# A change to a kernel

A Trainium2 kernel in raw Bass. Each change is traced through the code before it is run; then its result is given, and at the end why.

## The inputs

From the reference program:

~~~python
D_MODEL = 2048
BATCH = 1
SEQ = 256
DEPTH = 1
PLE_DIM = 256
EPS = 1e-6
CONV_CH = D_MODEL // 4
CONV_WIDTH = 31
GLA_HEADS = 4
GLA_DV = D_MODEL // 16
GLA_DK = GLA_DV // 2
GLA_GATE_RANK = 16
GLA_TAU = 16.0
GLA_CHUNK = 64
MOBA_HEADS = 8
MOBA_HD = D_MODEL // 16
MOBA_BLOCK = 256
MOBA_TOPK = 3
MOBA_Q_CHUNK = 64
N_BRANCH = 3
FFN_DIM = ((8 * D_MODEL // 3 + 255) // 256) * 256
FFN_CONV_WIDTH = 3
IN_SIZES = (2 * CONV_CH,
            GLA_HEADS * GLA_DK,
            GLA_HEADS * GLA_DK,
            GLA_HEADS * GLA_DV,
            GLA_HEADS * GLA_DV,
            GLA_GATE_RANK,
            MOBA_HEADS * MOBA_HD,
            MOBA_HEADS * MOBA_HD,
            MOBA_HEADS * MOBA_HD)
IN_COLS = sum(IN_SIZES)
kernel_name = "hybrid_conformer_gla_moba_block"
_drawn_inputs = setup_inputs
def setup_inputs(seed: int = 0) -> dict:
    key = jax.random.key(seed)
    ks = jax.random.split(key, 32)
    L, D, F = DEPTH, D_MODEL, FFN_DIM
    def w(k, shape, fan_in):
        return jax.random.normal(k, shape, jnp.float32) * (fan_in ** -0.5)
    def gain(k, shape):
        return 1.0 + 0.05 * jax.random.normal(k, shape, jnp.float32)
    def bias(k, shape):
        return 0.01 * jax.random.normal(k, shape, jnp.float32)
    return {
        "x": jax.random.normal(ks[0], (BATCH, SEQ, D), jnp.float32),
        "p": jax.random.normal(ks[1], (DEPTH, BATCH, SEQ, PLE_DIM), jnp.float32),
        "norm_mix_g": gain(ks[2], (L, D)),
        "w_in": w(ks[3], (L, D, IN_COLS), D),
        "conv_w": w(ks[4], (L, CONV_WIDTH, CONV_CH), CONV_WIDTH),
        "conv_b": bias(ks[5], (L, CONV_CH)),
        "conv_ln_g": gain(ks[6], (L, CONV_CH)),
        "conv_ln_b": bias(ks[7], (L, CONV_CH)),
        "w_conv_out": w(ks[8], (L, CONV_CH, D), CONV_CH),
        "gla_w_a2": w(ks[9], (L, GLA_GATE_RANK, GLA_HEADS * GLA_DK), GLA_GATE_RANK),
        "gla_b_a": bias(ks[10], (L, GLA_HEADS * GLA_DK)),
        "gla_norm_g": gain(ks[11], (L, GLA_DV)),
        "w_gla_out": w(ks[12], (L, GLA_HEADS * GLA_DV, D), GLA_HEADS * GLA_DV),
        "moba_q_norm_g": gain(ks[13], (L, MOBA_HD)),
        "moba_k_norm_g": gain(ks[14], (L, MOBA_HD)),
        "w_moba_out": w(ks[15], (L, MOBA_HEADS * MOBA_HD, D), MOBA_HEADS * MOBA_HD),
        "w_gate": w(ks[16], (L, D, N_BRANCH * D), D),
        "b_gate": bias(ks[17], (L, N_BRANCH * D)),
        "w_out": w(ks[18], (L, D, D), D),
        "norm_ffn_g": gain(ks[19], (L, D)),
        "w_up": w(ks[20], (L, D, 2 * F), D),
        "ffn_conv_w": w(ks[21], (L, FFN_CONV_WIDTH, 2 * F), FFN_CONV_WIDTH),
        "w_down": w(ks[22], (L, F, D), F),
        "norm_ple_g": gain(ks[23], (L, D)),
        "w_ple_gate": w(ks[24], (L, D, D), D),
        "w_ple": w(ks[25], (L, PLE_DIM, D), PLE_DIM),
    }
def setup_inputs(seed=0):
    import zlib
    import numpy as np
    out = dict(_drawn_inputs(seed))
    spreads = {}
    factors = {'conv_b': 8.0,
     'conv_ln_g': 3.001,
     'conv_ln_b': 27.555,
     'gla_b_a': 22.222,
     'gla_norm_g': 3.374,
     'moba_q_norm_g': 8.0,
     'moba_k_norm_g': 8.0,
     'b_gate': 8.0,
     'norm_ple_g': 26.56}
    for name, (base, spread) in spreads.items():
        noise = np.random.default_rng([zlib.crc32(name.encode()), seed]).standard_normal(out[name].shape)
        drawn = base * np.exp(spread * noise) if base else spread * noise
        out[name] = __import__('jax').numpy.asarray(drawn.astype(out[name].dtype))
    for name, factor in factors.items():
        out[name] = (out[name] * factor).astype(out[name].dtype)
    return out
~~~

## The kernel

This version passes the check below. Parts that the changes do not touch are left out, as marked.

~~~python
import numpy as np
import concourse.bass as bass
from concourse import mybir
F32 = mybir.dt.float32
F32R = mybir.dt.float32r
ALU = mybir.AluOpType
ACT = mybir.ActivationFunctionType
AX_X = mybir.AxisListType.X
P = 128
D = 2048
S = 256
TT = S // P
# ... lines 13 to 22 left out
RING = 4
W = 512
CH = 1024
QD = 4
C_VAL, C_GATE, C_QK, C_GV, C_GR, C_GA, C_MQ, C_MK, C_MV = 0, 512, 1024, 1536, 2048, 2560, 2576, 3600, 4624
GROUPS = []
def _plan():
    c = 0
    for name, count, chunks in (("val", 1, 8), ("gate", 1, 8), ("qk", 1, 8), ("alow", 1, 2),
                                ("gv", 1, 8), ("gr", 1, 8), ("mq", 1, 8), ("mk", 1, 8),
                                ("mq2", 1, 8), ("mk2", 1, 8), ("mv", 2, 8), ("yA", 4, 2),
                                ("gA", 4, 8), ("yB", 4, 2), ("gB", 4, 8), ("yC", 4, 4),
# ... lines 35 to 39 left out
UP1 = _plan()
PAIRS1, PAIRS2 = 6, 5
K1, K2 = PAIRS1 * QD, PAIRS2 * QD
DOWN1 = UP1 + 16 * PAIRS1
UP2 = DOWN1 + 4 * K1 // 2
DOWN2 = UP2 + 16 * PAIRS2
# ... lines 46 to 53 left out
FIRST = {(name, g): c0 for name, g, c0, _ in GROUPS}
# ... lines 55 to 57 left out
DECAY_CHUNKS = range(FIRST["alow", 0], LAST["alow", 0] + 1)
# ... lines 59 to 64 left out
MOBA = FIRST["yB", 0] - 4
# ... lines 66 to 71 left out
U_F = U_X1 + 4
U_X2 = U_F + PAIRS1 + PAIRS2
# ... lines 74 to 77 left out
class Down:
    def __init__(self, c0, steps, sevens, eights, unit0, stationaries, before):
        self.c0, self.steps, self.sevens = c0, steps, sevens
        self.size = 2 * steps
        self.unit0 = unit0
        self.made = stationaries
        self.g0 = before.g0 + 2 if before else 0
        self.t0 = before.t0 + sum(len(s) for s in before.sevens) if before else 0
# ... lines 86 to 101 left out
    def number(self, g, s):
        return self.t0 + sum(len(v) for v in self.sevens[:g]) + self.sevens[g].index(s)
    def through(self, g):
        return self.t0 + sum(len(v) for v in self.sevens[:g + 1])
FIRST_DOWN = Down(DOWN1, K1 // 2, ((4, 6, 8, 10), (3, 5, 7, 9)), ((0, 2, 4, 6, 8, 9, 10, 11),) * 2, U_F, 3, None)
SECOND_DOWN = Down(DOWN2, K2 // 2, ((4, 6, 8), (5, 7)), ((0, 2, 4, 6, 7, 8, 9), (0, 2, 4, 5, 6, 7, 8, 9)), U_F + PAIRS1, 4, FIRST_DOWN)
FORM_BLOCKS = 12
SEVEN_STEPS = SECOND_DOWN.through(1)
def trunk(nc, x, p, norm_mix_g, w_in, conv_w, conv_b, conv_ln_g, conv_ln_b, w_conv_out,
          gla_w_a2, gla_b_a, gla_norm_g, w_gla_out, moba_q_norm_g, moba_k_norm_g, w_moba_out,
          w_gate, b_gate, w_out, norm_ffn_g, w_up, ffn_conv_w, w_down,
# ... lines 113 to 123 left out
    raw = new("raw", [P, RING, CH])
    w_hi = new("w_hi", [P, RING, CH], F32R)
    w_lo = new("w_lo", [P, RING, CH], F32R)
# ... lines 127 to 200 left out
    t_sum = ar("t_sum", [P, 3, W], 0)
# ... lines 202 to 216 left out
    def sem(name):
        return nc.alloc_semaphore(name)
    chunk_landed = [sem(f"chunk_landed{i}") for i in range(RING)]
    chunk_high, chunk_split, chunk_used = sem("chunk_high"), sem("chunk_split"), sem("chunk_used")
    taken = [sem("taken0"), sem("taken1")]
    unit_full, unit_high, unit_split = sem("unit_full"), sem("unit_high"), sem("unit_split")
# ... lines 223 to 230 left out
        sem(n) for n in ("gain_turned", "gain_ready", "par_turned", "par_ready"))
    ssq_ready = sem("ssq_ready")
    xq_turned = sem("xq_turned")
    rx_ready = sem("rx_ready")
    glu_ready, glu_turned, glu_taken = sem("glu_ready"), sem("glu_turned"), sem("glu_taken")
    gqk_turned, gqk_ready = sem("gqk_turned"), sem("gqk_ready")
    gr_ready = sem("gr_ready")
    rs_spread, decay_bias_landed = sem("rs_spread"), sem("decay_bias_landed")
    act_step, dve_step, pool_step = sem("act_step"), sem("dve_step"), sem("pool_step")
    alow_copied = sem("alow_copied")
    la_sums, la_abs, la_exp, la_ready = sem("la_sums"), sem("la_abs"), sem("la_exp"), sem("la_ready")
    bc_sums, bc_ready = sem("bc_sums"), sem("bc_ready")
    conv_ready, mean_sums, xc_ready, xcsq_ready, var_sums, yh_ready, ytanh_ready = (
        sem(n) for n in ("conv_ready", "mean_sums", "xc_ready", "xcsq_ready", "var_sums", "yh_ready", "ytanh_ready"))
    xcsq_folded = sem("xcsq_folded")
    norm_sums, k_scaled, qk_turned, qk_taken = (sem(n) for n in ("norm_sums", "k_scaled", "qk_turned", "qk_taken"))
    exps_wanted, exps_ready, level_ready, level_sums, att_ready = (
        sem(n) for n in ("exps_wanted", "exps_ready", "level_ready", "level_sums", "att_ready"))
    gla_o, gla_osq, gla_r, gla_squares, gla_turned = (
        sem(n) for n in ("gla_o", "gla_osq", "gla_r", "gla_squares", "gla_turned"))
    sc_sums, sc_ready, sc_exp, pr_ready, pr_turned, pT_ready, pv_sums = (
        sem(n) for n in ("sc_sums", "sc_ready", "sc_exp", "pr_ready", "pr_turned", "pT_ready", "pv_sums"))
    gate_ready, gate_merged = sem("gate_ready"), sem("gate_merged")
    bias_landed = [sem("bias_landed0"), sem("bias_landed1")]
    m_turned = sem("m_turned")
    p_turned = sem("p_turned")
    x_turned = sem("x_turned")
    tap_ready, cg_ready, tg_ready = sem("tap_ready"), sem("cg_ready"), sem("tg_ready")
    r2_ready, pg_ready, out_ready = sem("r2_ready"), sem("pg_ready"), sem("out_ready")
# ... lines 260 to 270 stand in the diff
        return u + 1 - U_A
    def unit_dst(u):
        if u == U_A:
            return a_hi[:], a_lo[:], 4
        if u == U_B:
            return o_hi[:], o_lo[:], 4
        if u < U_P:
            return c_hi[:, u - U_C:u - U_C + 1, :], c_lo[:, u - U_C:u - U_C + 1, :], 1
        if u == U_P:
            return p_hi[:], p_lo[:], 2
        if u < U_X1:
            k = 4 * (u - U_M)
            return m_hi[:, k:k + 4, :], m_lo[:, k:k + 4, :], 4
        raise AssertionError(u)
    def decay_chunk(c):
        j = c - FIRST["alow", 0]
        return wa_both[:, 8 * j:8 * j + 8, :, :], raw[:, c % RING, :].rearrange("p (k n) -> p k n", k=8)[:, :, 0:GLA_RANK]
    def tokens(a):
        return a[:].rearrange("p (t j) s -> p t (j s)", t=TT)
    def turned(g):
        return (fa if g % 2 == 0 else fb)[:].rearrange("p b (j s) -> p (b j) s", j=2)
    def input_slot(k):
        e = k // 2
        return turned(e)[:, 2 * (k % 2) + (e // 2) % 2, :]
    def wait_taken(eng, n):
        eng.wait_ge(taken[n % 2], n // 2 + 1)
    NG_UP1 = N_STRAIGHT
    NG_DOWN1 = NG_UP1 + 2 * PAIRS1
    NG_UP2 = NG_DOWN1 + 4
    NG_DOWN2 = NG_UP2 + 2 * PAIRS2
# ... lines 301 to 308 left out
    X_HALF = 3 * (SECOND_DOWN.g0 + 2) + 1
    def ple_turned(g):
        return acc[0] if g == 1 else turned(g)
    def seven_steps():
        for st, kt0 in ((FIRST_DOWN, 0), (SECOND_DOWN, K1)):
            for g in range(2):
                for s in st.sevens[g]:
                    c = st.c0 + g * st.size + 2 * s
                    row, col = (kt0 + 2 * st.pair_of[g, s]) * P, 2 * g * W
                    yield st.number(g, s), c, row, col
# ... lines 319 to 321 left out
    def _(sp):
        def chunk(c, src, k, i=None, step=0):
            if i is not None:
                sp.wait_ge(chunk_split, i * step + (c - RING + 1))
            elif c >= RING:
                sp.wait_ge(chunk_split, c - RING + 1)
            sp.dma_start(raw[:, c % RING, :].rearrange("p (k n) -> p k n", k=k),
                         src.rearrange("(k p) n -> p k n", p=P)).then_inc(chunk_landed[c % RING], 16)
# ... lines 330 to 332 left out
        for name, g, c0, n in GROUPS:
            if name == "gate":
                sp.dma_start(bias[:, 0, 0:S], gla_b_a[0].unsqueeze(0).broadcast_to([P, S])).then_inc(decay_bias_landed, 16)
            if name == "gB" and g == 1:
                sp.wait_ge(chunk_used, FIRST["gB", 0])
                sp.dma_start(ptok[:], p[0, 0].rearrange("(t p) n -> p t n", p=P)).then_inc(p_landed, 16)
            if name in ("gA", "gB", "gC"):
                k = 4 * "ABC".index(name[1]) + g
                if k >= 2:
                    wait_taken(sp, NUMBER["g" + "ABC"[(k - 2) // 4], (k - 2) % 4])
                sp.dma_start(bias[:, k % 2, :], b_gate[0, k * W:(k + 1) * W].unsqueeze(0).broadcast_to([P, W])).then_inc(bias_landed[k % 2], 16)
            for j in range(n):
                c = c0 + j
                if c == 0:
                    first = raw[:, 0, :].rearrange("p (k n) -> p k n", k=2)
                    for k in range(2):
                        rows_k = slice(k * P, (k + 1) * P)
                        sp.dma_start(xtok[:, :, rows_k], x[0, :, rows_k].rearrange("(t p) n -> p t n", p=P)).then_inc((first_x, x_landed[0])[k], 16)
                        sp.dma_start(first[:, k, :], wi[rows_k, C_VAL:C_VAL + W]).then_inc((first_landed, chunk_landed[0])[k], 16)
                    continue
                if c < START:
                    k = slice(2 * c * P, 2 * c * P + 2 * P)
                    sp.dma_start(xtok[:, :, k], x[0, :, k].rearrange("(t p) n -> p t n", p=P)).then_inc(x_landed[c], 16)
                if name in cols:
                    chunk(c, wi[j * 256:(j + 1) * 256, cols[name]:cols[name] + W], 2)
                elif name == "alow":
                    chunk(c, wi[j * 1024:(j + 1) * 1024, C_GA:C_GA + P], 8)
                elif name == "mv":
                    chunk(c, wi[j * 256:(j + 1) * 256, C_MV + g * W:C_MV + (g + 1) * W], 2)
                elif name in ("gA", "gB", "gC"):
                    col = "ABC".index(name[1]) * D + g * W
                    chunk(c, wg[j * 256:(j + 1) * 256, col:col + W], 2)
                else:
                    w = {"yA": w_conv_out, "yB": w_gla_out, "yC": w_moba_out, "wout": w_out, "ple": w_ple}[name][0]
                    chunk(c, w[j * 256:(j + 1) * 256, g * W:(g + 1) * W], 2)
        def up(c0, pairs, pair0):
            with sp.Fori(0, pairs) as i:
                for part in range(2):
                    for j in range(8):
# ... lines 372 to 377 stand in the diff
                c, row, col = st.c0 + k, (kt0 + 2 * st.pair_of[g, s]) * P, (2 * g + side) * W
                if side and st.is_seven(k):
# ... lines 380 to 391 stand in the diff
        down(FIRST_DOWN, 0)
        up(UP2, PAIRS2, PAIRS1)
        down(SECOND_DOWN, K1)
        for g in range(4):
            for j in range(8):
                chunk(GATE_AT[g] + j, w_ple_gate[0][j * 256:(j + 1) * 256, g * W:(g + 1) * W], 2)
            if g >= 2:
                chunk(GATE_AT[g] + 8, w_ple[0][:, g * W:(g + 1) * W], 2)
        for g in range(4):
            for t in range(TT):
                if t == 0 or g == 3:
                    sp.wait_ge(out_ready, g + t + 1)
                sp.dma_start(out[0, t * P:(t + 1) * P, g * W:(g + 1) * W], fin[:, g, t, :]).then_inc(out_landed[g % 2], 16)
        for s in range(2):
            sp.wait_ge(out_landed[s], 16 * 2 * TT)
    @block.gpsimd
    def _(pool):
        nc.gpsimd.memset(ones[:], 1.0).then_inc(pool_step, 1)
        nc.gpsimd.memset(small[:, 15:16], -0.5).then_inc(pool_step, 1)
        pool.wait_ge(pool_step, 2)
        nc.gpsimd.affine_select(out=ident[:], in_=ones[:], compare_op=ALU.is_equal, fill=0.0, base=0,
                                pattern=[[-1, P]], channel_multiplier=1).then_inc(consts, 1)
        def rsqrt(n, cols, at=0):
            pool.wait_ge(ms_ready, n)
            nc.gpsimd.tensor_tensor(ms[:, at:at + cols], ms[:, at:at + cols], small[:, 15:16].to_broadcast([P, cols]),
                                    ALU.pow).then_inc(rs_ready, 1)
        n = 2
# ... lines 419 to 425 left out
        pool.wait_ge(chunk_used, 2)
# ... lines 427 to 434 left out
        n += 1
        pool.wait_ge(pool_step, n)
        blocks = tri[:].rearrange("p (b n) -> p b n", n=GLA_CHUNK)
        nc.gpsimd.affine_select(out=blocks, in_=blocks, compare_op=ALU.is_ge, fill=0.0, base=0,
                                pattern=[[-GLA_CHUNK, P // GLA_CHUNK], [0, GLA_CHUNK]],
                                channel_multiplier=1).then_inc(pool_step, 1)
        n += 1
        pool.wait_ge(pool_step, n)
        nc.gpsimd.affine_select(out=tri[:], in_=tri[:], compare_op=ALU.is_ge, fill=0.0, base=0,
                                pattern=[[1, P]], channel_multiplier=-1).then_inc(pool_step, 1)
        n += 1
        nc.gpsimd.memset(masks[:], 1.0).then_inc(pool_step, 1)
        n += 1
        for i in range(7):
            half = 1 << i
            v = masks[:, i, :].rearrange("p (b l) -> p b l", l=half)
            pool.wait_ge(pool_step, n)
            nc.gpsimd.affine_select(out=v, in_=v, compare_op=ALU.is_ge, fill=0.0, base=0,
                                    pattern=[[-2 * half, P // (2 * half)], [0, half]],
                                    channel_multiplier=1).then_inc(pool_step, 1)
            n += 1
            pool.wait_ge(pool_step, n)
            nc.gpsimd.affine_select(out=v, in_=v, compare_op=ALU.is_ge, fill=0.0, base=half - 1,
                                    pattern=[[2 * half, P // (2 * half)], [0, half]],
                                    channel_multiplier=-1).then_inc(pool_step if i < 6 else consts, 1)
            n += 1
# ... lines 461 to 478 stand in the diff
            nc.tensor.matmul(dst, stat_hi, mov_hi, start=first, stop=False, skip_group_check=True)
            nc.tensor.matmul(dst, stat_hi, mov_lo, start=False, stop=False, skip_group_check=True)
            return nc.tensor.matmul(dst, stat_lo, mov_hi, start=False, stop=last, skip_group_check=True)
        def wide_chunk(c, part, kt, first, last, low_first, i, step):
            pe.wait_ge(chunk_split, i * step + (c + 1))
            tiles = [(k, j, slice(k * W + j * P, k * W + (j + 1) * P)) for k in range(2) for j in range(QD)]
            def joined():
                for k, j, w in tiles:
                    mm = nc.tensor.matmul(wide[part][:, j, :], w_hi[:, c % RING, w], h_both[:, kt + k, :, :].rearrange("p h s -> p (h s)"),
                                          start=first and k == 0, stop=last and low_first and k == 1, skip_group_check=True)
                return mm
            def low():
                for k, j, w in tiles:
                    mm = nc.tensor.matmul(wide[part][:, j, S:2 * S], w_lo[:, c % RING, w], h_hi[:, kt + k, :],
                                          start=False, stop=last and not low_first and k == 1, skip_group_check=True)
                return mm
            if low_first:
                low()
                mm = joined()
            else:
                joined()
                mm = low()
            mm.then_inc(chunk_used, 1)
        def token_chunk(c, s, a_h, a_l, kt, first, last, i=None, step=0):
            pe.wait_ge(chunk_split, c + 1 if i is None else i * step + (c + 1))
            dst = flat(acc[s])
            for t in range(TT):
                for k in range(2):
# ... lines 507 to 509 left out
                    nc.tensor.matmul(o, sh, w_hi[:, c % RING, w], start=first and k == 0, stop=False, skip_group_check=True)
                    nc.tensor.matmul(o, sh, w_lo[:, c % RING, w], start=False, stop=False, skip_group_check=True)
                    mm = nc.tensor.matmul(o, sl, w_hi[:, c % RING, w], start=False, stop=last and k == 1, skip_group_check=True)
                if c in (END - 2, END - 1) and t < TT - 1:
                    mm.then_inc(tile0_sums, 1)
            mm.then_inc(chunk_used, 1)
# ... lines 516 to 568 left out
        def opening_chunk(c):
            dst = flat(acc[0])
            o = [dst[:, t * W:(t + 1) * W] for t in range(TT)]
            for k in range(2):
# ... lines 573 to 579 left out
                for t in range(TT):
                    nc.tensor.matmul(o[t], h_hi[:, kt, t * P:(t + 1) * P], w_hi[:, c % RING, w], start=kt == 0, stop=False, skip_group_check=True)
                pe.wait_ge(input_low, kt + 1)
                for t in range(TT):
                    nc.tensor.matmul(o[t], h_lo[:, kt, t * P:(t + 1) * P], w_hi[:, c % RING, w], start=False, stop=False, skip_group_check=True)
                if kt == 0:
                    turn_input(1)
            for k in range(2):
# ... lines 588 to 591 left out
                for t in range(TT):
                    mm = nc.tensor.matmul(o[t], h_hi[:, 2 * c + k, t * P:(t + 1) * P], w_lo[:, c % RING, k * W:(k + 1) * W],
                                          start=False, stop=False, skip_group_check=True)
            mm.then_inc(chunk_used, 1)
# ... lines 596 to 645 left out
        def probs_v(h):
# ... lines 647 to 650 left out
            else:
                pe.wait_ge(unit_full, filled(U_C + h - 1))
# ... lines 653 to 661 left out
        def turn_m(g):
            pe.wait_ge(unit_full, filled(U_M + g))
# ... lines 664 to 670 left out
        for c in range(UP1):
# ... lines 672 to 686 left out
            elif name == "alow":
# ... lines 688 to 692 left out
                mm.then_inc(chunk_used, 1)
# ... lines 694 to 696 left out
            elif name == "yB":
# ... lines 698 to 759 left out
            if c == GLA + 48:
                pe.wait_ge(unit_full, filled(U_B))
# ... lines 762 to 769 left out
            if c == FIRST["gC", 0] + 4:
# ... lines 771 to 800 left out
        def eight(st, g, s):
            base, pair_ = banks(g)[0], st.pair_of[g, s]
            if g == 0:
                pe.wait_ge(unit_split, st.unit0 + pair_ // 2 + 1)
            for side in range(2):
                c = st.c0 + g * st.size + 2 * s + side
                pe.wait_ge(chunk_split, c + 1)
                for t in range(TT):
                    o = psum[:, base + 2 * t + side, :]
                    for k in range(2):
                        w = slice(k * W, (k + 1) * W)
                        a = slice(t * P, (t + 1) * P)
                        mm = products(o, f_hi[:, 2 * pair_ + k, a], f_lo[:, 2 * pair_ + k, a], w_hi[:, c % RING, w], w_lo[:, c % RING, w],
                                      s == 0 and k == 0, s == st.steps - 1 and k == 1)
                mm.then_inc(chunk_used, 1)
        def seven(st, g, s, own_free):
            u = st.sevens[g].index(s)
            n_, (base, own) = st.number(g, s), banks(g)
            first, last = u == 0, u == len(st.sevens[g]) - 1
            c = st.c0 + g * st.size + 2 * s
            one, two = slice(0, W), slice(W, 2 * W)
# ... lines 822 to 827 left out
            def loaded(c_, w):
                return w_hi[:, c_ % RING, w], w_lo[:, c_ % RING, w]
            def summed(j):
                return t_hi[:, j, :], t_lo[:, j, :]
            if g == 0:
                pe.wait_ge(unit_split, st.unit0 + u + 1)
                pe.wait_ge(form_split, st.form0 + u + 1)
            pe.wait_ge(chunk_split, c + 1)
            products(psum[:, base, :], *kept(kb, low), *loaded(c, two), False, False)
            if first:
                own_free(g)
            products(psum[:, own, :], *kept(ka, low), *loaded(c, one), first, last).then_inc(chunk_used, 1)
            pe.wait_ge(chunk_split, c + 2)
            products(psum[:, base + 1, :], *made(2), *loaded(c + 1, two), False, False)
            products(psum[:, own + 3, :], *(made(3) if st.made == 4 else kept(ka, high_)), *loaded(c + 1, one), first, last).then_inc(chunk_used, 1)
            pe.wait_ge(t_split, n_ + 1)
            products(psum[:, own + 1, :], *made(0), *summed(0), first, last)
            products(psum[:, own + 2, :], *made(1), *summed(1), first, last)
            products(psum[:, base + 2, :], *kept(kb, high_), *summed(2), False, False).then_inc(t_used, 1)
# ... lines 847 to 852 left out
        up(UP1, PAIRS1, NG_UP1, True)
        for g in range(2):
            pe.wait_ge(taken[banks(g)[0] // 4], NG_DOWN1 // 2 + g)
            for s in range(FIRST_DOWN.steps):
                if s in FIRST_DOWN.sevens[g]:
                    seven(FIRST_DOWN, g, s, first_own)
                else:
                    eight(FIRST_DOWN, g, s)
        up(UP2, PAIRS2, NG_UP2, False)
        for g in range(2):
            pe.wait_ge(taken[banks(g)[0] // 4], NG_DOWN2 // 2 + g)
            for s in range(SECOND_DOWN.steps):
                if s in SECOND_DOWN.sevens[g]:
                    seven(SECOND_DOWN, g, s, second_own)
                else:
                    eight(SECOND_DOWN, g, s)
# ... lines 869 to 894 left out
    def _(act):
# ... lines 896 to 900 left out
        def high(c, i=None, step=0):
            highs[0] = c + 1 if i is None else i * step + (c + 1)
            if i is None:
                act.wait_ge(chunk_landed[c % RING], 16 * (c // RING + 1))
                if c >= RING:
                    act.wait_ge(chunk_used, c - RING + 1)
            else:
                act.wait_ge(chunk_landed[c % RING], i * (16 * step // RING) + 16 * (c // RING + 1))
                act.wait_ge(chunk_used, i * step + (c - RING + 1))
            if i is None and c in DECAY_CHUNKS:
                dst, src = decay_chunk(c)
                A.copy(dst[:, :, 0, :], src).then_inc(chunk_high, 1)
            else:
                A.copy(w_hi[:, c % RING, :], raw[:, c % RING, :]).then_inc(chunk_high, 1)
        def unit_to_high(u, src, dst, need=None):
            act.wait_ge(unit_full, filled(u) if need is None else need)
# ... lines 917 to 923 left out
        for c in range(START):
            if c > 2:
                high(c)
            for k in (2 * c, 2 * c + 1):
                act.wait_ge(xq_turned, k + 1)
                A.mul(h_hi[:, k, :], input_slot(k), par[:, R_MIX + k:R_MIX + k + 1]).then_inc(input_high, 1)
                if k == 0:
                    act.wait_ge(first_landed, 16)
                    A.copy(w_hi[:, 0, 0:W], raw[:, 0, 0:W]).then_inc(first_high, 1)
                if k == 1:
                    act.wait_ge(chunk_landed[0], 16)
                    A.copy(w_hi[:, 0, W:2 * W], raw[:, 0, W:2 * W]).then_inc(chunk_high, 1)
            if c == 1:
                act.wait_ge(chunk_landed[1], 16)
                A.copy(w_hi[:, 1, 0:W], raw[:, 1, 0:W]).then_inc(first_high, 1)
                A.copy(w_hi[:, 1, W:2 * W], raw[:, 1, W:2 * W]).then_inc(chunk_high, 1)
# ... lines 940 to 962 left out
        def take(number, dst, src, scale=None):
            if scale is None:
                return A.copy(dst, src).then_inc(taken[number % 2], 1)
            return A.mul(dst, src, scale).then_inc(taken[number % 2], 1)
        def take_scaled(number, dst, col):
            src = tokens(acc[number % 2])
            for t in range(TT):
                last = A.mul(dst[:, t, :], src[:, t, :], rx[:, col + t:col + t + 1])
            return last
        def each_token(func, dst, src, col):
            for t in range(TT):
                last = A.activation(dst[:, t, :], src[:, t, :], func, scale=rx[:, col + t:col + t + 1])
            return last
        for c in range(START, UP1 + 12):
            high(c)
            e = c - RING
            if c - 3 in GROUP_AT and GROUP_AT[c - 3][0] == "ple":
                e = c - 3
            if e in GROUP_AT and e == LAST[GROUP_AT[e][:2]] and not (GROUP_AT[e][0] == "ple" and e == c - RING):
# ... lines 982 to 984 left out
                if name == "ple":
                    act.wait_ge(chunk_used, e + 1)
# ... lines 987 to 1012 left out
                elif name in ("yB", "yC"):
                    if name == "yB" and g == 0:
# ... lines 1015 to 1093 left out
            if c == FIRST["gC", 0] + 9:
# ... lines 1095 to 1106 left out
        def low_part(k, dst, i, used):
            act.wait_ge(chunk_used, used)
            earlier()
            A.copy(dst[:, :, 2:], wide[k][:, :, S:2 * S]).then_inc(low_sums, 1)
        def taps0(src, dst, col, i, need):
            act.wait_ge(up_scaled, need)
            earlier()
            for j in range(QD):
                last = A.mul(dst[:, j, :], src[:, j, 2:2 + S], fw[:, 2, bass.ds(i * QD + (col + j), 1)])
            last.then_inc(tap_ready, 1)
        def up_pair(i, c0, pair0, u0, forms, take_over=None):
# ... lines 1118 to 1126 left out
            for k in range(15, 20):
                if take_over is None or k < 16:
                    high(c0 + k, i, 16)
                else:
                    take_over(k - 16)
            low_part(1, upv, i, i * 16 + (c0 + 16))
            for k in range(20, 28):
                if take_over is None:
                    high(c0 + k, i, 16)
                else:
                    take_over(k - 16)
                if k == 20:
                    taps0(upv, cv, FT + 4 * pair0, i, i * 2 + (2 * pair0 + 2))
                if k == 22:
                    earlier()
                    unit_to_high(0, full[:, 0, :, :], f_hi[:, bass.ds(i * QD, QD), :], need=i + (filled(u0) - 4))
                    if forms:
                        act.wait_ge(form_full, i + (forms.form0 + 1))
                        A.copy(form_hi[:, bass.ds(i * forms.made, forms.made), :], form[:, 0:forms.made, :]).then_inc(form_high, 1)
        def down_high(st, k):
            if not st.is_seven(k):
                high(st.c0 + k)
                return
            g, s, side = st.place(k)
            n_ = st.number(g, s)
            if side:
# ... lines 1153 to 1159 stand in the diff
        def seven_out(st, g):
            own = banks(g)[1]
            act.wait_ge(t_used, st.through(g))
            if st.g0 + g:
                act.wait_ge(x_step, 3 * (st.g0 + g))
            A.copy(p1m[:, 0, :], psum[:, own, :])
            A.mul(q7m[:, 0:W], psum[:, own + 3, :], -1.0)
            A.copy(q7m[:, W:2 * W], psum[:, own + 3, :]).then_inc(seven_copied, 1)
        def first_high_(k):
            down_high(FIRST_DOWN, k)
        def second_high(k):
            down_high(SECOND_DOWN, k)
        with act.Fori(0, FIRST_DOWN.forms) as i:
            up_pair(i, UP1, 0, U_F, FIRST_DOWN)
        for i in range(FIRST_DOWN.forms, PAIRS1):
            up_pair(i, UP1, 0, U_F, None, first_high_ if i == PAIRS1 - 1 else None)
        for k in range(12, 2 * FIRST_DOWN.size + 12):
            first_high_(k)
            if k in FIRST_DOWN.seven_out:
                earlier()
                seven_out(FIRST_DOWN, FIRST_DOWN.seven_out[k])
        with act.Fori(0, SECOND_DOWN.forms) as i:
            up_pair(i, UP2, PAIRS1, U_F + PAIRS1, SECOND_DOWN)
        for i in range(SECOND_DOWN.forms, PAIRS2):
            up_pair(i, UP2, PAIRS1, U_F + PAIRS1, None, second_high if i == PAIRS2 - 1 else None)
        for c in range(DOWN2 + 12, END + 4):
# ... lines 1186 to 1190 left out
            if k in SECOND_DOWN.seven_out:
                earlier()
                seven_out(SECOND_DOWN, SECOND_DOWN.seven_out[k])
            for g, at_ in enumerate((SECOND_DOWN.size + 6, SECOND_DOWN.size + 8, 2 * SECOND_DOWN.size + 4, 2 * SECOND_DOWN.size + 6)):
# ... lines 1195 to 1200 left out
            for g in range(3):
                if c == PLEG + 8 * g + (13 if g == 0 else 11):
                    number = NG_PLEG + g
                    act.wait_ge(chunk_used, PLEG + 8 * g + 8)
# ... lines 1205 to 1212 left out
        for t in range(TT):
            if t == 0:
                act.wait_ge(tile0_sums, 1)
            else:
                act.wait_ge(chunk_used, GATE_AT[3] + 8)
# ... lines 1218 to 1220 left out
    def _(dve):
        V = nc.vector
# ... lines 1223 to 1231 left out
        def split(c, i=None, step=0):
            splits[0] = c + 1 if i is None else i * step + (c + 1)
            dve.wait_ge(chunk_high, c + 1 if i is None else i * step + (c + 1))
            if i is None and c in DECAY_CHUNKS:
                dst, src = decay_chunk(c)
                V.tensor_tensor(dst[:, :, 1, :], src, dst[:, :, 0, :].bitcast(F32), ALU.subtract).then_inc(chunk_split, 1)
            else:
                V.tensor_tensor(w_lo[:, c % RING, :], raw[:, c % RING, :], w_hi[:, c % RING, :].bitcast(F32),
# ... lines 1240 to 1250 left out
        def first_half(w, high_done, split_done):
            dve.wait_ge(high_done, 1)
            V.tensor_tensor(w_lo[:, 0, w], raw[:, 0, w], w_hi[:, 0, w].bitcast(F32), ALU.subtract).then_inc(split_done, 1)
# ... lines 1254 to 1266 left out
        def x_add(g, last_chunk, number):
            dve.wait_ge(chunk_used, last_chunk + 1)
# ... lines 1269 to 1277 left out
        def gate_sum(k, last_chunk, number):
            dve.wait_ge(chunk_used, last_chunk + 1)
# ... lines 1280 to 1311 left out
        def level_exponents(n):
# ... lines 1313 to 1315 left out
            if n < 8:
                b = bc[:].rearrange("p (b two l) -> p b two l", two=2, l=half)
                e = ex[:].rearrange("p (b two l) -> p b two l", two=2, l=half)
# ... lines 1319 to 1334 left out
        def level_scale(n):
            dve.wait_ge(exps_ready, n)
            dve.wait_ge(level_sums, n)
            if n < 8:
                half = 1 << (n - 1)
                for h in range(2):
                    r = slice(64 * h, 64 * h + 64)
                    q, e = (a[r, 0:2 * S].rearrange("p (x two l) -> p x two l", two=2, l=half)[:, :, 1, :] for a in (gqk, ex))
# ... lines 1343 to 1348 left out
        def level_add(n):
# ... lines 1350 to 1366 left out
            dst = att[:, 0:8, :].rearrange("p m t -> p (m t)").rearrange("p (x two l) -> p x two l", two=2, l=half)[:, :, 1, :]
# ... lines 1368 to 1374 left out
        for c in range(START, UP1 + 12):
# ... lines 1376 to 1397 left out
            if c == LAST["alow", 0] + RING:
                earlier()
                dve.wait_ge(chunk_used, LAST["alow", 0] + 1)
# ... lines 1401 to 1409 left out
            if c == DECAY + 4:
# ... lines 1411 to 1413 left out
                m, n_ = ex[:].rearrange("p (t n) -> p t n", t=TT), lqk[:, 0:2 * S].rearrange("p (t n) -> p t n", t=TT)
                dve.wait_ge(decay_bias_landed, 16)
                for t in range(TT):
                    last = V.scalar_tensor_tensor(n_[:, t, :], z[:, t, :], rx[:, t:t + 1], bias[:, 0, 0:S], ALU.mult, ALU.add)
                step(last)
                sync()
                step(V.tensor_scalar(m, n_, 0.0, None, ALU.min))
                sync()
                step(V.tensor_scalar(n_, n_, 0.0, None, ALU.max))
# ... lines 1423 to 1471 left out
            if c == GLA + 2:
                earlier()
                dve.wait_ge(ytanh_ready, 1)
                V.scalar_tensor_tensor(full[:, U_A % 2, :, :], tanhg[:], 1.0, val[:], ALU.add, ALU.mult).then_inc(unit_full, 1)
# ... lines 1476 to 1502 left out
            if c == GLA + 50:
# ... lines 1504 to 1506 left out
                V.tensor_tensor(full[:, U_B % 2, :, :].rearrange("p j s -> p (j s)").rearrange("p (t n) -> p t n", n=GLA_DV),
                                gr[:].rearrange("p j s -> p (j s)").rearrange("p (t n) -> p t n", n=GLA_DV),
                                ms[:, 0:8].unsqueeze(2).broadcast_to([P, 8, GLA_DV]), ALU.mult).then_inc(unit_full, 1)
# ... lines 1510 to 1537 left out
            if i % 4 == 3 and 15 <= i < 15 + 4 * HEADS:
# ... lines 1539 to 1541 left out
                V.tensor_copy(full[:, (U_C + h) % 2, 0, :], fb[:, 1, 0:S]).then_inc(unit_full, 1)
# ... lines 1543 to 1545 left out
            for b in range(3):
                for g in range(4):
# ... lines 1548 to 1552 left out
                    if c == LAST[name, g] + (6 if b < 2 else 4):
# ... lines 1554 to 1558 left out
                        else:
# ... lines 1560 to 1563 left out
                            else:
                                V.tensor_tensor(tokens(full[:, (U_M + g) % 2, :, :]), merged[:, :, q], yb[:, :, q],
                                                ALU.add).then_inc(unit_full, 1)
# ... lines 1567 to 1569 left out
            if c == FIRST["gC", 0] + 8:
                earlier()
                dve.wait_ge(p_turned, 1)
                V.tensor_copy(full[:, U_P % 2, 0:2, :].rearrange("p j s -> p (j s)"), fa[:, 0, :]).then_inc(unit_full, 1)
            if c == FIRST["gC", 0] + 10:
# ... lines 1575 to 1583 left out
            if c == UP1 + 3:
                earlier()
                x_mean(5)
            if c == UP1 + 10:
# ... lines 1588 to 1595 left out
        def up_pair(i, c0, group0, pair0, u0, d0, forms, take_over=None):
            def later(k):
                if take_over is None:
# ... lines 1599 to 1606 left out
            def conv(src, dst, col, taps):
                dve.wait_ge(tap_ready, i * 2 + taps)
                for j in range(QD):
                    last = V.scalar_tensor_tensor(dst[:, j, :], src[:, j, 1:1 + S], fw[:, 1, bass.ds(i * QD + (col + j), 1)],
                                                  dst[:, j, :], ALU.mult, ALU.add)
                last.then_inc(dve_step, 1)
            def conv2(src, dst, col, count, done):
                dve.wait_ge(dve_step, i * 2 + count)
                for j in range(QD):
                    last = V.scalar_tensor_tensor(dst[:, j, :], src[:, j, 0:S], fw[:, 0, bass.ds(i * QD + (col + j), 1)],
# ... lines 1617 to 1640 left out
            if forms:
                a11, a21, a12, a22 = (full[:, 0, 2 + j, t * P:(t + 1) * P] for j in range(2) for t in range(TT))
                s3 = a21 if forms.made == 3 else form[:, 3, :]
                n2 = i * 2 + 2 * forms.form0
                V.tensor_tensor(full[:, 0, :, :], cg[:], cv[:], ALU.mult).then_inc(form_step if forms.made == 3 else unit_full, 1)
                if forms.made == 3:
                    dve.wait_ge(form_step, n2 + 1)
                    V.tensor_tensor(form[:, 0, :], a21, a22, ALU.subtract)
                    V.tensor_tensor(s3, a21, a11, ALU.subtract).then_inc(unit_full, 1)
                    dve.wait_ge(unit_full, i + (filled(u0) - 4))
                else:
                    dve.wait_ge(unit_full, i + (filled(u0) - 4))
                    V.tensor_tensor(form[:, 0, :], a21, a22, ALU.subtract)
                    V.tensor_tensor(s3, a21, a11, ALU.subtract).then_inc(form_step, 1)
                    dve.wait_ge(form_step, n2 + 1)
                V.tensor_tensor(form[:, 1, :], a22, s3, ALU.subtract).then_inc(form_step, 1)
                dve.wait_ge(form_step, n2 + 2)
                V.tensor_tensor(form[:, 2, :], a12, form[:, 1, :], ALU.subtract).then_inc(form_full, 1)
            else:
                V.tensor_tensor(full[:, 0, :, :], cg[:], cv[:], ALU.mult).then_inc(unit_full, 1)
            later(23)
            earlier()
            dve.wait_ge(unit_high, i + (u0 + 1))
            V.tensor_tensor(f_lo[:, bass.ds(i * QD, QD), :], full[:, 0, :, :], f_hi[:, bass.ds(i * QD, QD), :].bitcast(F32),
                            ALU.subtract).then_inc(unit_split, 1)
            if forms:
                m = bass.ds(i * forms.made, forms.made)
                dve.wait_ge(form_high, i + (forms.form0 + 1))
                V.tensor_tensor(form_lo[:, m, :], form[:, 0:forms.made, :], form_hi[:, m, :].bitcast(F32),
# ... lines 1670 to 1676 stand in the diff
                split(c)
# ... lines 1678 to 1695 stand in the diff
                if n_:
                    dve.wait_ge(t_used, n_)
                V.tensor_tensor(t_lo[:], t_sum[:], t_hi[:].bitcast(F32), ALU.subtract).then_inc(t_split, 1)
        added = [0]
        def x_sum(g, v, w):
            if added[0]:
                dve.wait_ge(x_step, added[0])
            ins = V.tensor_tensor(v, v, w, ALU.add)
            ins.then_inc(x_step, 1)
            added[0] += 1
            return ins
        def seven_banks(st, g):
            own = banks(g)[1]
            dve.wait_ge(t_used, st.through(g))
            dve.wait_ge(seven_copied, st.g0 + g + 1)
            V.tensor_tensor(p1m[:, 1, :], p1m[:, 0, :], psum[:, own + 2, :], ALU.subtract).then_inc(seven_step, 1)
            dve.wait_ge(seven_step, st.g0 + g + 1)
            V.tensor_tensor(q5m[:], psum[:, own + 1, :], p1m[:, 1, :], ALU.subtract).then_inc(taken[own // 4], 1)
        def seven_adds(st, g, j):
            col = 2 * g * W
            if j == 0:
                dve.wait_ge(taken[banks(g)[1] // 4], (NG_DOWN1, NG_DOWN2)[st.g0 // 2] // 2 + g + 1)
                x_sum(g, xtok[:, :, col + W:col + 2 * W], q5m[:].unsqueeze(1).broadcast_to([P, TT, W]))
            if j == 1:
                x_sum(g, xtok[:, :, col:col + W], p1m[:])
            if j == 2:
                x_sum(g, xtok[:, 1, col:col + 2 * W], q7m)
        def eight_banks(st, g, half=None):
            base, col = banks(g)[0], 2 * g * W
            dve.wait_ge(chunk_used, st.c0 + (g + 1) * st.size)
            dve.wait_ge(x_step, added[0])
            n0, n1 = (0, 2) if half is None else (half, half + 1)
            v = xtok[:, :, col + n0 * W:col + n1 * W].rearrange("p t (b n) -> p t b n", n=W)
# ... lines 1729 to 1735 left out
        def down_outputs(st, k):
# ... lines 1737 to 1746 left out
            if k in st.eight_out:
                earlier()
                g = st.eight_out[k]
                if g and st is SECOND_DOWN:
# ... lines 1751 to 1754 left out
        def first_split_(k):
            down_split(FIRST_DOWN, k)
        def second_split(k):
            down_split(SECOND_DOWN, k)
        with dve.Fori(0, FIRST_DOWN.forms) as i:
            up_pair(i, UP1, NG_UP1, 0, U_F, d0, FIRST_DOWN)
        for i in range(FIRST_DOWN.forms, PAIRS1):
            up_pair(i, UP1, NG_UP1, 0, U_F, d0, None, first_split_ if i == PAIRS1 - 1 else None)
        d0 += 2 * PAIRS1
        for k in range(12, 2 * FIRST_DOWN.size + 12):
            first_split_(k)
            down_outputs(FIRST_DOWN, k)
# ... lines 1767 to 1769 left out
        with dve.Fori(0, SECOND_DOWN.forms) as i:
            up_pair(i, UP2, NG_UP2, PAIRS1, U_F + PAIRS1, d0, SECOND_DOWN)
        for i in range(SECOND_DOWN.forms, PAIRS2):
            up_pair(i, UP2, NG_UP2, PAIRS1, U_F + PAIRS1, d0, None, second_split if i == PAIRS2 - 1 else None)
        d0 += 2 * PAIRS2
        steps[0] = d0
        for c in range(DOWN2 + 12, END + 5):
# ... lines 1777 to 1779 left out
            down_outputs(SECOND_DOWN, k)
            if PLEG + 12 <= c:
                earlier()
            for g, at_ in enumerate((SECOND_DOWN.size + 7, SECOND_DOWN.size + 9, 2 * SECOND_DOWN.size + 4, 2 * SECOND_DOWN.size + 7)):
# ... lines 1784 to 1804 left out
            if c == PLEG + 29:
                cols = slice(2 * W, 3 * W)
                dve.wait_ge(chunk_used, PLE2 + 1)
# ... lines 1808 to 1815 left out
        for t in range(TT):
            if t == 0:
                dve.wait_ge(tile0_sums, 2)
            else:
                dve.wait_ge(chunk_used, END)
# ... lines 1821 to 1825 left out
_INS = ["x", "p", "norm_mix_g", "w_in", "conv_w", "conv_b", "conv_ln_g", "conv_ln_b", "w_conv_out",
        "gla_w_a2", "gla_b_a", "gla_norm_g", "w_gla_out", "moba_q_norm_g", "moba_k_norm_g", "w_moba_out",
        "w_gate", "b_gate", "w_out", "norm_ffn_g", "w_up", "ffn_conv_w", "w_down",
        "norm_ple_g", "w_ple_gate", "w_ple"]
def kernel(**inputs):
# ... lines 1831 to 1834 left out
    for name in _INS:
        a = np.ascontiguousarray(inputs[name])
        arrays[f"in_{name}"] = a
        args.append(nc.dram_tensor(f"in_{name}", a.shape, mybir.dt.from_np(a.dtype), kind="ExternalInput").ap())
    out = nc.dram_tensor("out_0", (1, S, D), F32, kind="ExternalOutput").ap()
# ... lines 1840 to 1842 left out
~~~

## The check

Each version is built for the chip and then run in the instruction-level simulator with its race detector on. The run must end, and the outputs must be finite and agree with the reference within bounds. A version can fail by a data race, a semaphore race, a deadlock, NaN or inf, wrong values, a read of memory that it has not written, or a refusal by the build. The simulator fills memory that was never written with NaN and refuses most reads of bytes that still belong to an earlier tile.

## Change 1, to the kernel above

~~~diff
--- before.py
+++ after.py
@@ -260,11 +260,11 @@
     tile0_sums, tile_gate, gate_halved = sem("tile0_sums"), sem("tile_gate"), sem("gate_halved")
     cv_ready = sem("cv_ready")
     form_step, form_full, form_high, form_split = sem("form_step"), sem("form_full"), sem("form_high"), sem("form_split")
-    first_landed_, third_landed = sem("first_landed_"), sem("third_landed")
-    copied, added_up = sem("copied"), sem("added_up")
-    first_sums = nc.dram_tensor("first_sums", (SEVEN_STEPS, P, W), F32).ap()
+    t_landed, third_landed = sem("t_landed"), sem("third_landed")
+    prepared, third_ready = sem("prepared"), sem("third_ready")
+    t_sums = nc.dram_tensor("t_sums", (SEVEN_STEPS, P, 3 * W), F32).ap()
     third_sums = nc.dram_tensor("third_sums", (SEVEN_STEPS, P, W), F32).ap()
-    t_summed, t_step, t_high, t_split, t_used = sem("t_summed"), sem("t_step"), sem("t_high"), sem("t_split"), sem("t_used")
+    t_high, t_split, t_used = sem("t_high"), sem("t_split"), sem("t_used")
     seven_copied, seven_step, x_step, pads_ready = sem("seven_copied"), sem("seven_step"), sem("x_step"), sem("pads_ready")
     rB_taken, low_sums, up_scaled = sem("rB_taken"), sem("low_sums"), sem("up_scaled")
     def filled(u):
@@ -372,6 +372,8 @@
                         chunk(c0 + 8 * part + j,
                               w_up[0][j * 256:(j + 1) * 256, bass.ds(i * W + (part * FFN + pair0 * W), W)],
                               2, i, 16)
+        def kt_pairs(st):
+            return PAIRS1 if st is FIRST_DOWN else PAIRS2
         def down(st, kt0):
             for k in range(2 * st.size):
                 g, s, side = st.place(k)
@@ -380,12 +382,15 @@
                     n_ = st.number(g, s)
                     sp.wait_ge(chunk_split, c - RING + 1)
                     sp.dma_start(raw[:, c % RING, W:2 * W], w_down[0][row + P:row + 2 * P, col:col + W]).then_inc(chunk_landed[c % RING], 16)
-                    sp.wait_ge(added_up, 32 * (n_ + 1))
+                    sp.wait_ge(third_ready, 32 * (n_ + 1))
                     sp.dma_start(raw[:, c % RING, 0:W], third_sums[n_]).then_inc(third_landed, 16)
                     if n_:
                         sp.wait_ge(t_high, n_)
                         sp.wait_ge(t_split, n_)
-                    sp.dma_start(t_sum[:, 0, :], first_sums[n_]).then_inc(first_landed_, 16)
+                    sp.wait_ge(prepared, 96 * (n_ + 1))
+                    if n_ == st.t0:
+                        sp.wait_ge(unit_full, filled(st.unit0 + kt_pairs(st) - 1) - 4)
+                    sp.dma_start(t_sum[:].rearrange("p b n -> p (b n)"), t_sums[n_]).then_inc(t_landed, 16)
                 else:
                     chunk(c, w_down[0][row:row + 2 * P, col:col + W], 2)
         up(UP1, PAIRS1, 0)
@@ -461,18 +466,30 @@
         rsqrt(1, TT)
         for k, (cols, first) in enumerate(((8, 0), (8, 0), (TT, STAT_CONV), (8, 0), (8, 0), (8, 0), (TT, 0), (TT, 0))):
             rsqrt(2 + k, cols, first)
-            if k == 6:
-                for n_, c, row, col in seven_steps():
+            for n_, c, row, col in seven_steps():
+                begin, apart, behind = (FIRST["yB", 0] + 8, 14, 5) if n_ < SECOND_DOWN.t0 else (UP1 + 12, 28, 6)
+                if k == behind:
                     up_, down_ = slice(row, row + P), slice(row + P, row + 2 * P)
                     one, two = slice(col, col + W), slice(col + W, col + 2 * W)
-                    st = FIRST_DOWN if n_ < SECOND_DOWN.t0 else SECOND_DOWN
-                    start_, apart = (UP1 + 12, 10) if st is FIRST_DOWN else (UP2 + 4, 12)
-                    pool.wait_ge(chunk_used, start_ + apart * (n_ - st.t0))
-                    pool.dma_start(first_sums[n_], w_down[0][up_, one]).then_inc(copied, 16)
-                    pool.dma_start(third_sums[n_], w_down[0][up_, two]).then_inc(copied, 16)
-                    pool.wait_ge(copied, 32 * (n_ + 1))
-                    pool.dma_start(first_sums[n_], w_down[0][up_, two], accum_op=ALU.add).then_inc(added_up, 16)
-                    pool.dma_start(third_sums[n_], w_down[0][down_, two], accum_op=ALU.add).then_inc(added_up, 16)
+                    n3 = n_ if n_ < SECOND_DOWN.t0 else n_ - SECOND_DOWN.t0
+                    w, t1, t2, t4 = w_down[0], *(t_sums[n_, :, i * W:(i + 1) * W] for i in range(3))
+                    pool.wait_ge(chunk_used, begin + apart * n3)
+                    pool.dma_start(t1, w[up_, one]).then_inc(prepared, 16)
+                    pool.dma_start(third_sums[n_], w[up_, two]).then_inc(third_ready, 16)
+                    pool.wait_ge(prepared, 96 * n_ + 16)
+                    pool.dma_start(t1, w[up_, two], accum_op=ALU.add).then_inc(prepared, 16)
+                    pool.wait_ge(third_ready, 32 * n_ + 16)
+                    pool.dma_start(third_sums[n_], w[down_, two], accum_op=ALU.add).then_inc(third_ready, 16)
+                    pool.wait_ge(prepared, 96 * n_ + 32)
+                    pool.dma_start(t2, t1).then_inc(prepared, 16)
+                    pool.wait_ge(prepared, 96 * n_ + 48)
+                    pool.dma_start(t2, w[down_, two], accum_op=ALU.add).then_inc(prepared, 16)
+                    pool.wait_ge(prepared, 96 * n_ + 64)
+                    pool.dma_start(t4, t2).then_inc(prepared, 16)
+                    pool.wait_ge(prepared, 96 * n_ + 80)
+                    pool.dma_start(t4, w[down_, one], accum_op=ALU.add).then_inc(prepared, 16)
+                    pool.wait_ge(prepared, 96 * (n_ + 1))
+                    pool.wait_ge(third_ready, 32 * (n_ + 1))
     @block.tensor
     def _(pe):
         def products(dst, stat_hi, stat_lo, mov_hi, mov_lo, first, last):
@@ -1153,7 +1170,7 @@
                 act.wait_ge(third_landed, 16 * (n_ + 1))
             high(st.c0 + k)
             if side:
-                act.wait_ge(t_summed, n_ + 1)
+                act.wait_ge(t_landed, 16 * (n_ + 1))
                 if n_:
                     act.wait_ge(t_used, n_)
                 A.copy(t_hi[:], t_sum[:]).then_inc(t_high, 1)
@@ -1670,7 +1687,6 @@
                                 ALU.subtract).then_inc(form_split, 1)
             for k in range(24, 28):
                 later(k)
-        t_steps = [0]
         def down_split(st, k):
             c = st.c0 + k
             if not st.is_seven(k):
@@ -1678,18 +1694,6 @@
                 return
             g, s, side = st.place(k)
             n_ = st.number(g, s)
-            if not side:
-                b21, b22 = (raw[:, (c + h) % RING, W:2 * W] for h in range(2))
-                dve.wait_ge(chunk_landed[c % RING], 16 * (c // RING + 1))
-                dve.wait_ge(chunk_landed[(c + 1) % RING], 16 * ((c + 1) // RING + 1))
-                if n_:
-                    dve.wait_ge(t_high, n_)
-                    dve.wait_ge(t_split, n_)
-                dve.wait_ge(first_landed_, 16 * (n_ + 1))
-                V.tensor_tensor(t_sum[:, 1, :], t_sum[:, 0, :], b22, ALU.add).then_inc(t_step, 1)
-                t_steps[0] += 1
-                dve.wait_ge(t_step, t_steps[0])
-                V.tensor_tensor(t_sum[:, 2, :], t_sum[:, 1, :], b21, ALU.add).then_inc(t_summed, 1)
             split(c)
             if side:
                 dve.wait_ge(t_high, n_ + 1)
~~~

### Trace

1. The hunks in order.
 - Semaphores: `first_landed_`, `copied`, `added_up`, `t_summed`, `t_step` go. `t_landed`, `prepared`, `third_ready` come. DRAM `first_sums` [13,P,W] becomes `t_sums` [13,P,3W].
 - `kt_pairs(st)` is added: 6 or 5.
 - SP, side 1 of a seven step: waits on `third_ready`, `prepared` and, once per `Down`, `unit_full`. One DMA fills all of `t_sum`.
 - - Pool: the preparation moves from k == 6 to k == 5 (first Down) and k == 6 (second), and builds the three sums of `t_sums` in DRAM.
 - ACT: the `t_summed` wait becomes `t_landed`.
 - DVE: `t_steps` and the two additions with their waits go.

2. Numbers. `sevens` are (4,6,8,10),(3,5,7,9), so 8 steps, n_ 0..7. The second has (4,6,8),(5,7), so n_ 8..12. `SEVEN_STEPS` = `SECOND_DOWN.through(1)` = 13, and `SECOND_DOWN.t0` = 8. Index 12 fits both DRAM tensors.

3. Are the new sums the old ones? Old: slot 0 was up/one + up/two. Slot 1 added `b22 = raw[(c+1)%RING, W:2W]`, the down rows at column (2g+1)W. Slot 2 added `b21 = raw[c%RING, W:2W]`, the down rows at 2gW. New: t1 = w[up,one] + w[up,two], t2 = t1 + w[down,two], t4 = t2 + w[down,one]. `seven_steps` yields col = 2gW, so `one` and `two` are those columns. Same values, same slots.

4. `prepared` counts. Six DMAs of 16 per step make 96.
 - n_ = 0: t1 lands at 16; the add waits 16 and makes 32; the t2 copy waits 32 and makes 48; its add waits 48 and makes 64; the t4 copy waits 64 and makes 80; its add waits 80 and makes 96.
 - n_ = 7: the waits run from 688 to 768.
 - n_ = 12: 1168 up to 1248.
 The Trainium skill's DMA page says an accumulating DMA must wait for the semaphore of an earlier access to the same bytes, and that the same queue is not a substitute for that wait. Each add does wait, and each copy waits for the add it reads. Could two DMAs in flight fill one count? Between consecutive `prepared` DMAs there is always a wait for the full count, and the step ends on `96 * (n_ + 1)`. That closes it.

5. `third_ready`: 32 per step; the add waits 32n_+16 and the step ends at 32(n_+1). It uses a separate semaphore from the overlapping t1 DMAs, so SP's `32 * (n_ + 1)` is met only by finished work.

6. Does the earlier Pool work block an `rsqrt` that something needs? At k = 5 Pool has done rsqrt(7), then waits on `chunk_used` from yB0+8 to yB0+8+14*7 = yB0+106. The printed part of the plan gives yB 8, gB 32, yC 16 chunks; gC and wout come before `UP1` too. With gC 4x8 and wout 4x8 that is about 120, so yB0+106 falls before `UP1`; their counts stand on left-out lines. The next one, rsqrt(8) with (TT, 0), matches the statistics of x after wout, since `x_mean(5)` stands at UP1+3. The PE can reach yB0+106 without it. The second Down: UP1+12 to UP1+12+28*4 = UP1+124. UP1 to DOWN1 is 96 chunks and DOWN1 is 4*24/2 = 48, so 124 lies inside the first down phase. Those sevens need only n_ 0..7, finished at k = 5. The last rsqrt, (TT, 0), serves the final norm, after all of this. No cycle.

7. Is k = 5 reached before yB0? The eight-column entries are five: four for the q/k halves and one for GLA's `ms[:, 0:8]`, which feeds `unit_full` U_B that yB consumes. Were it later, Pool would simply start later.

8. SP's new `unit_full` wait: `filled(st.unit0 + kt_pairs(st) - 1) - 4`. ACT waits `i + (filled(u0) - 4)` for pair i; with i = 5 this is the same number as filled(U_F+5)-4, `filled` being linear there. So the wait means the last pair's product is done. For the second: U_F+6+4, matching i = 4.

9. Can that wait deadlock? It stands at n_ = 0, c = DOWN1+9. By then SP has issued down chunks 0..8, the second half of 9 and the third sums. The last DVE pair runs `later(k)` as down chunk k-16, and `later(23)`, chunk 7, follows the `unit_full` product. So the product needs at most chunk 6. Chunk 6 is issued and needs nothing from chunk 9. ACT's k = 22 unit copy waits on the product, not the reverse. n_ = 8 has the same s = 4 and take-over, hence the same offsets. Progress is assured.

10. Who else owns the bytes of `t_sum`? `ar("t_sum", [P, 3, W], 0)` is an arena tile of 6144 bytes; what shares offset 0 is left out. Previously only slot 0 was written by DMA this early, after `chunk_split` DOWN1+6, while slots 1 and 2 were written by DVE at k = 24, after the unit's `f_lo`. Now all three land after the last `unit_full`. That increment is on the instruction that reads `cg` and `cv`, and the taps, convolutions and gate activations precede it by data dependence. `full` is still read afterwards, by ACT and by `f_lo`. Nothing printed places `full` in those bytes.

11. Reuse of `t_sum` between steps: for n_ ≥ 1 SP waits `t_high` n_ and `t_split` n_, so ACT's copy and DVE's `t_lo` of the previous step are over. ACT waits `t_landed` 16(n_+1), with one DMA outstanding; DVE reads after `t_high` n_+1, which follows ACT's wait. Ordered.

12. Removed DVE waits: `chunk_landed` guarded only the deleted reads of `raw`. `split` still waits `chunk_high`, whose ACT side waits for the landing, with `third_landed` for the replaced half. SP reuses `raw` after `chunk_split`. Nothing remains open.

13. Legality: the accumulating DMAs are issued from Pool, as the Trainium skill's DMA page requires; dtypes are fp32 throughout, so there is no cast. Shapes [P,W] match the slices, and [P,3W] matches the flattened `t_sum`. `t_sums` rows are 2 KiB runs. SBUF does not grow.

14. Weighing: counts, values, order and progress agree. The riskiest new access is the DMA into slots 1 and 2 of `t_sum` at the start of each Down, over arena bytes of the up phase; the `unit_full` wait on the last pair's product closes it as far as printed. The remaining doubt is the arena map. The forecast is a pass.

Verdict before the run: it passes the check (chance of passing: 79 in 100).

### Result

The version passed the check. It also gave the right result on a Trainium2 chip.

## Why change 1 passed

A near version failed with a semaphore race:

~~~text
SemaphoreRace: SP (I-936) waits for semaphore $211 prepared >= 768, which can be met by Pool (I-1475) (incremented it to 768) and also by Pool (I-1475) (incremented it to 768), Pool (I-1479) (incremented it to 784), Pool (I-1482) (incremented it to 800), Pool (I-1486) (incremented it to 816), Pool (I-1488) (incremented it to 832), Pool (I-1490) (incremented it to 848), Pool (I-1492) (incremented it to 864), Pool (I-1494) (incremented it to 880), Pool (I-1497) (incremented it to 896), Pool (I-1501) (incremented it to 912), Pool (I-1503) (incremented it to 928), Pool (I-1505) (incremented it to 944), Pool (I-1507) (incremented it to 960), Pool (I-1509) (incremented it to 976), Pool (I-1512) (i [cut]
~~~

From that version to this one:

~~~diff
--- before.py
+++ after.py
@@ -489,4 +489,6 @@
                     pool.wait_ge(prepared, 96 * n_ + 80)
                     pool.dma_start(t4, w[down_, one], accum_op=ALU.add).then_inc(prepared, 16)
+                    pool.wait_ge(prepared, 96 * (n_ + 1))
+                    pool.wait_ge(third_ready, 32 * (n_ + 1))
     @block.tensor
     def _(pe):
~~~

The most fragile place is the boundary between two preparation steps on Pool. Inside a step each later `prepared` DMA stands behind a full count, for example `pool.wait_ge(prepared, 96 * n_ + 80)` before the last add. The closing `pool.wait_ge(prepared, 96 * (n_ + 1))` keeps the next step's first `t1` copy from being issued while that add is in flight; `pool.wait_ge(third_ready, 32 * (n_ + 1))` does the same for the third sum.

The near version lacks just these two waits. Its message names SP's `prepared >= 768`, which is 96 × 8, the wait of step n_ = 7, and lists increments to 784, 800 and on beside the one to 768. By the code, 784 is step 8's `t1` copy, issued with nothing having waited for 768.

The rule comes from the message and the DMA page of the Trainium skill: with two DMAs in flight on one semaphore, a later one's early engine increments can fill the count before the earlier one has landed. SP could then load an unfinished `t_sums[7]`. The code leaves every step boundary open in that version; why the message names 768 is not shown. The near version on a chip is not run.

The trace in hindsight. Step 4 decided it: it asked whether two DMAs could fill one count and closed it with the step's final wait, the line that the near version lacks; step 5 did the same for `third_ready`. The counts hold: 688 to 768 for n_ = 7, 1168 to 1248 for n_ = 12, 13 steps. Step 13 is loose in one detail: a `t_sums` row is 3W fp32, 6 KiB, and only the W-wide slices that Pool moves are 2 KiB runs; the verdict does not rest on it.

Step 14 ranked the `t_sum` arena as riskiest, while the near version broke at step 4's place. Step 6 leaned on left-out chunk counts for gC and wout, step 7 on an assumed order of the `rsqrt` calls, step 9 on the hidden body of `later`, step 10 on the unseen arena map. The pass settles those doubts for the checker, and the chip run gave the right result.

To carry over. When a chain of DMAs counts on one semaphore across loop trips and some wait is for the count at a trip's end, check that the last DMA of a trip is known to have landed in full before the first of the next trip is issued (here by a wait), not only that the waits inside the trip are full.
